# A change to a kernel

A Trainium2 kernel in raw Bass. Each change is traced through the code before it is run; then its result is given, and at the end why.

## The inputs

From the reference program:

~~~python
D_MODEL = 1024
BATCH = 1
SEQ = 256
DEPTH = 2
CONV_CH = D_MODEL // 2
CONV_WIDTH = 31
NSA_HEADS = 8
NSA_KV_HEADS = 2
HEAD_DIM = (D_MODEL // 2) // NSA_HEADS
CMP_BLOCK = 32
CMP_STRIDE = 16
CMP_HIDDEN = 256
SEL_BLOCK = 64
SEL_TOP_N = 16
WINDOW = 512
Q_BLOCK = 128
FORCE_SCORE = 1e4
SHORT_CONV_WIDTH = 3
MEM_LEN = 256
XA_HEADS = 4
XA_HEAD_DIM = D_MODEL // XA_HEADS
N_GROUPS = 4
EXPERTS_PER_GROUP = 8
N_EXPERTS = N_GROUPS * EXPERTS_PER_GROUP
EXPERT_HIDDEN = D_MODEL // 2
EXPERT_TOP_K = 2
DISPATCH_ROWS = 256
DN_ALPHA = (2 * DEPTH) ** 0.25
DN_BETA = (8 * DEPTH) ** -0.25
LN_EPS = 1e-5
NEG_INF = -1e30
KV_COLS = NSA_KV_HEADS * HEAD_DIM
EVEN_SPLIT_SIZES = (CONV_CH, CONV_CH, NSA_HEADS * HEAD_DIM, KV_COLS, KV_COLS, KV_COLS, KV_COLS, KV_COLS, KV_COLS, 3 * NSA_HEADS)
EVEN_IN_COLS = sum(EVEN_SPLIT_SIZES)
kernel_name = 'hybrid_conformer_nsa_shortconv_hmoe'
~~~

The reference program's inputs, by name, type and shape:

~~~text
x: float32 [1, 256, 1024]
mem: float32 [1, 256, 1024]
mem_wk: float32 [1024, 1024]
mem_wv: float32 [1024, 1024]
ev_w_in: float32 [1, 1024, 2328]
ev_conv_w: float32 [1, 31, 512]
ev_conv_b: float32 [1, 512]
ev_cnorm_g: float32 [1, 512]
ev_cnorm_b: float32 [1, 512]
ev_cmp_pe_k: float32 [1, 32, 64]
ev_cmp_w1_k: float32 [1, 2048, 256]
ev_cmp_w2_k: float32 [1, 256, 64]
ev_cmp_pe_v: float32 [1, 32, 64]
ev_cmp_w1_v: float32 [1, 2048, 256]
ev_cmp_w2_v: float32 [1, 256, 64]
ev_w_out: float32 [1, 1024, 1024]
od_w_in: float32 [1, 1024, 3072]
od_conv_w: float32 [1, 3, 1024]
od_w_out: float32 [1, 1024, 1024]
ln_mix_g: float32 [2, 1024]
ln_mix_b: float32 [2, 1024]
xa_wq: float32 [2, 1024, 1024]
xa_wo: float32 [2, 1024, 1024]
ln_xa_g: float32 [2, 1024]
ln_xa_b: float32 [2, 1024]
moe_wg: float32 [2, 1024, 4]
moe_bg: float32 [2, 4]
moe_we: float32 [2, 1024, 4, 8]
moe_be: float32 [2, 4, 8]
moe_w1: float32 [2, 32, 1024, 512]
moe_w3: float32 [2, 32, 1024, 512]
moe_w2: float32 [2, 32, 512, 1024]
ln_ffn_g: float32 [2, 1024]
ln_ffn_b: float32 [2, 1024]
~~~

## The kernel

This version passes the check below. Parts that the changes do not touch are left out, as marked.

~~~python
# ... lines 1 to 3 stand in the diff
F32 = mybir.dt.float32
BF16 = mybir.dt.bfloat16
U32 = mybir.dt.uint32
I32 = mybir.dt.int32
ACT = mybir.ActivationFunctionType
ALU = mybir.AluOpType
AX = mybir.AxisListType.X
P = 128
D = 1024
S = 256
TT = S // P
KC = D // P
DEPTH = 2
CONV_CH = D // 2
CC = CONV_CH // P
TAPS = 31
PAD = TAPS - 1
# ... lines 21 to 23 left out
NCMP = (S - 32) // CMP_STRIDE + 1
XH = 4
NG = 4
EPG = 8
NE = NG * EPG
CAP = 32
# ... lines 30 to 37 stand in the diff
GELU_A = 0.044715
GELU_B = 0.7978845608028654
LN_COUNT = 3 * DEPTH
C_CB, C_CG, C_CN, C_OD, C_PK, C_PV, C_ALL = 0, 4, 8, 12, 36, 52, 68
class Steps:
    def __init__(self, eng, sem):
        self.eng, self.sem, self.n = eng, sem, 0
    def mark(self, ins):
        ins.then_inc(self.sem, 1)
        self.n += 1
        return self.n
    def wait(self, n=None):
        self.eng.wait_ge(self.sem, self.n if n is None else n)
    def do(self, ins):
        self.mark(ins)
        self.wait()
def program(nc, T, out):
    ctx = ExitStack()
    with ctx:
        def sb(name, shape, dt=F32):
            return ctx.enter_context(nc.sbuf_tensor(name, shape, dt))
# ... lines 59 to 80 stand in the diff
        pcT = sb("pcT", [16, 2, S])
        k_cmpT = sb("k_cmpT", [P, 2, 16])
        v_cmp = sb("v_cmp", [16, 2, HD])
# ... lines 84 to 87 left out
        scr = sb("scr", [P, 2, S])
        ident = sb("ident", [P, P])
        tri = sb("tri", [P, P])
        ones = sb("ones", [P, P])
        onesc = sb("onesc", [P, P])
        causal = sb("causal", [P, P])
        causal16 = sb("causal16", [P, P], BF16)
        ident16 = sb("ident16", [P, P], BF16)
        cmask = sb("cmask", [P, TT, 16])
# ... lines 97 to 107 stand in the diff
        wr = sb("wr", [P, DEPTH, KC, NG + NE])
        rbias = sb("rbias", [P, DEPTH, NG + NE])
        lg = sb("lg", [P, TT, NG + NE])
# ... lines 111 to 116 left out
        etmp = sb("etmp", [P, TT, NG, EPG])
        e01 = sb("e01", [P, 2, TT, EPG])
        rs = sb("rs", [P, 8, TT])
# ... lines 120 to 128 stand in the diff
            for names, sizes in shapes:
                n = 1
                for x_ in sizes:
                    n *= x_
                v_ = flat[:, at:at + n]
                at += n
                if len(sizes) > 1:
# ... lines 136 to 159 stand in the diff
        x_loaded = sem("x_loaded")
        mem_loaded = sem("mem_loaded")
        rows_loaded = sem("rows_loaded")
# ... lines 163 to 193 left out
        xT_half = sem("xT_half")
        gexp_in = sem("gexp_in")
        gexp = sem("gexp")
# ... lines 197 to 205 stand in the diff
                self.hid_done = sem(f"{name}_hid_done")
                self.tanh_done = sem(f"{name}_tanh_done")
                self.glu_done = sem(f"{name}_glu_done")
                self.hidden_ready = sem(f"{name}_hidden_ready")
                self.hidT_ready = sem(f"{name}_hidT_ready")
                self.comb_done = sem(f"{name}_comb_done")
                self.comb_ready = sem(f"{name}_comb_ready")
                self.y_done = sem(f"{name}_y_done")
                self.y_ready = sem(f"{name}_y_ready")
                self.scattered = sem(f"{name}_scattered")
                self.disp_built = sem(f"{name}_disp_built")
# ... lines 217 to 230 stand in the diff
        def claim(pe, key, bank=None):
            b = rotation[0] if bank is None else bank
            if bank is None:
                rotation[0] = (b + 1) % 8
            if fills[b]:
                pe.wait_ge(bank_drained[b], fills[b])
# ... lines 237 to 239 left out
        def filled(ins, key):
            ins.then_inc(bank_filled[bank_of[key][0]], 1)
        def wait_filled(eng, key):
            b, n = bank_of[key]
            eng.wait_ge(bank_filled[b], n)
            return banks[b]
        def drained(ins, key):
            ins.then_inc(bank_drained[bank_of[key][0]], 1)
# ... lines 248 to 268 stand in the diff
                slot_last[s] = (weights_used, len(order))
                sp.dma_start(dst_view(ring[:, s, :]), src).then_inc(loaded[s], 16)
            def load_cols(key, w, c0, n=512):
# ... lines 272 to 276 left out
            sp.dma_start(x[:, :, :], T["x"][0].rearrange("(t p) d -> p t d", p=P)).then_inc(x_loaded, 16)
            load_cols("av", T["ev_w_in"][0], 0)
            load_cols("ag", T["ev_w_in"][0], 512)
            sp.dma_start(rows1[0:TAPS * CC, :], T["ev_conv_w"][0].rearrange("j (c p) -> (j c) p", p=P)).then_inc(rows_loaded, 16)
            for c, n in ((C_CB, "ev_conv_b"), (C_CG, "ev_cnorm_g"), (C_CN, "ev_cnorm_b")):
                sp.dma_start(rows2[c:c + CC, :], T[n][0].rearrange("(c p) -> c p", p=P)).then_inc(rows_loaded, 16)
            sp.dma_start(rows2[C_OD:C_OD + 24, :], T["od_conv_w"][0].rearrange("j (c p) -> (j c) p", p=P)).then_inc(rows_loaded, 16)
            for c, n in ((C_PK, "ev_cmp_pe_k"), (C_PV, "ev_cmp_pe_v")):
                sp.dma_start(rows2[c:c + 16, :], T[n][0].rearrange("(j l) d -> j (l d)", l=2)).then_inc(rows_loaded, 16)
            sp.dma_start(gb[:, :, :], T["mem"][0].rearrange("(t p) d -> p t d", p=P)).then_inc(mem_loaded, 16)
# ... lines 287 to 290 left out
            load_cols("mk1", T["mem_wk"], 512)
            for b, n in enumerate(("ev_cmp_w1_k", "ev_cmp_w1_v")):
                load(f"c{b}", lambda r: r.rearrange("p (j n) -> p j n", j=16),
# ... lines 294 to 303 stand in the diff
                    load_out("wo_mix0b", T["ev_w_out"][0], 512)
                else:
                    for h in range(2):
                        for part, c0 in (("c", D), ("h", 2 * D), ("b", 0)):
                            load_cols(f"od_{part}{h}", T["od_w_in"][0], c0 + 512 * h)
                    load_out("wo_mix1a", T["od_w_out"][0], 0)
                    load_out("wo_mix1b", T["od_w_out"][0], 512)
                for h in range(2):
# ... lines 312 to 342 stand in the diff
            sp.wait_ge(stored, 16 * TT)
        @block.tensor
        def _(pe):
            mm = nc.tensor.matmul
            used = [0]
            def release(ins, key):
                assert order[used[0]] == key, (order[used[0]], key)
                used[0] += 1
                ins.then_inc(weights_used, 1)
            def keep_warm(ps, n):
                for _ in range(n):
                    mm(ps[:, :], zero16[:, 0:P], zero16[:, :], start=True, stop=True)
            def transposed(key, src):
                for t in range(TT):
                    for h in range(2):
                        ps = claim(pe, (key, t, h))
                        if key[0] == "n" and h == 0:
                            if t == 1 or key[1] % 3 == 2:
                                keep_warm(ps, (20, 10)[t])
                            pe.wait_ge(n_ready, 2 * key[1] + t + 1)
# ... lines 363 to 580 left out
            for L in range(DEPTH):
# ... lines 582 to 646 left out
                    xattend(h)
                    if h > 0:
                        xweigh(h - 1)
# ... lines 650 to 655 stand in the diff
                for t in range(TT):
                    for h in range(2):
                        wait_drained(pe, (("n", 3 * L + 1), t, h))
# ... lines 659 to 666 left out
                ps = claim(pe, ("pos", L))
                keep_warm(ps, 15)
# ... lines 669 to 683 stand in the diff
                        for q in range(Q):
                            w = D // Q
# ... lines 686 to 692 stand in the diff
                                     start=(k == 0), stop=(k == KC - 1))
                    ins.then_inc((fam.w1_used, fam.hid_done)[m], 1)
                def turn(fam, dg):
                    for t in range(TT):
# ... lines 697 to 703 stand in the diff
                            ins = mm(bY[qs[q], 0:n], hidT[:, c, :], w[:, c, q * n:(q + 1) * n], start=(c == 0), stop=(c == 3))
                    ins.then_inc(fam.y_done, 1)
                def scatter(fam, cb, yy):
                    for t in range(TT):
                        for q in range(Q):
                            n = D // Q
# ... lines 710 to 768 stand in the diff
                if L + 1 < DEPTH:
                    transposed(("n", 3 * L + 2), x)
        def gain_bias(eng, ops, st, i, t):
            eng.wait_ge(gb_loaded, 32 * (i + 1))
            if i < LN_COUNT - 1:
                for h in range(2):
                    wait_filled(eng, (("n", i), t, h))
            else:
                eng.wait_ge(n_ready, 2 * i + t + 1)
            st.do(ops.tensor_tensor(x[:, t, :], x[:, t, :], gb[:, 0, :], ALU.mult))
            ops.tensor_tensor(x[:, t, :], x[:, t, :], gb[:, 1, :], ALU.add).then_inc(x_ready[t], 1)
        def norm_dve(st, v, i):
            if i == 0:
                v.wait_ge(small_loaded, 16 * 12)
            def stats(t):
                if i:
                    v.wait_ge(x_ready[t], i)
                for h in range(2):
# ... lines 787 to 797 left out
                    else:
                        key = ("f", i, t, h)
# ... lines 800 to 809 left out
            def to_xT(t):
# ... lines 811 to 813 left out
                pv = ps[:, :].rearrange("p (k s) -> p k s", k=4)
# ... lines 815 to 838 left out
        def _(v):
            st = Steps(v, dve_step)
            tt, ts, stt, cp = nc.vector.tensor_tensor, nc.vector.tensor_scalar, nc.vector.scalar_tensor_tensor, nc.vector.tensor_copy
# ... lines 842 to 872 left out
            base = st.n
# ... lines 874 to 928 left out
            for r in range(2):
                ps = wait_filled(v, ("sc", r))
                for t in range(TT):
                    sv = ps[:, t * 64:(t + 1) * 64].rearrange("p (c n) -> p c n", n=16)[:, :, 0:NCMP]
                    pv = pc[:, t, :, :].rearrange("p (c r) n -> p r c n", r=2)[:, r, :, 0:NCMP]
# ... lines 934 to 964 left out
            def soft_out(h, t):
# ... lines 966 to 971 left out
                pv = prob[:, h % 2, t, 0:2 * n].rearrange("p (b k) -> p b k", b=2)
# ... lines 973 to 985 left out
            for L in range(DEPTH):
# ... lines 987 to 1005 left out
                def x_out(h):
# ... lines 1007 to 1010 left out
                    pv = prob[:, h % 2, :, 0:S]
                    tt(pv, pv, s2.unsqueeze(2).to_broadcast([P, 2, S]), ALU.mult).then_inc(prob_ready, 1)
                x_in(0)
                for h in range(XH):
# ... lines 1015 to 1018 left out
                    drained(cp(probT[:, h % 2, 0, :, :], ps[:, :].rearrange("p (m s) -> p m s", m=2)), ("xp", L, h))
# ... lines 1020 to 1022 left out
                drained(tt(lg[:, :, :], ps[:, 0:128].rearrange("p (t n) -> p t n", t=TT)[:, :, 0:NG + NE],
# ... lines 1024 to 1031 left out
                st.mark(ts(rs[:, 0, :], top[:, :, 0, 0], -1.0, None, ALU.mult))
                st.wait()
                cp(topf[:, :, 0, :], topi[:, :, 0, :]).then_inc(gexp_in, 1)
# ... lines 1035 to 1040 stand in the diff
                st.wait()
                for t in range(TT):
                    st.mark(nc.vector.tensor_reduce(esel[:, t, :], etmp[:, t, :, :].rearrange("p g e -> p e g"), AX, ALU.add))
# ... lines 1044 to 1050 left out
                tt(rs[:, 2, :], top[:, :, 1, 1], top[:, :, 1, 0], ALU.subtract).then_inc(eexp_in, 1)
# ... lines 1052 to 1058 left out
                for t in range(TT):
                    ins = tt(mk[:, t, :, :], ohg[:, t, :].unsqueeze(2).to_broadcast([P, NG, EPG]),
                             esel[:, t, :].unsqueeze(1).to_broadcast([P, NG, EPG]), ALU.mult)
# ... lines 1062 to 1075 stand in the diff
                    stt(out=glu, in0=th, scalar=1.0, in1=banks[5][:, 0:P], op0=ALU.add, op1=ALU.mult).then_inc(fam.glu_done, 1)
                def glu_out(fam):
# ... lines 1078 to 1090 stand in the diff
                st.do(tt(rs[:, 4, :], rs[:, 4, :], rs[:, 1, :], ALU.mult))
                st.do(nc.vector.reciprocal(rs[:, 4, :], rs[:, 4, :]))
                st.do(tt(rs[:, 5, :], rs[:, 4, :], rs[:, 3, :], ALU.mult))
# ... lines 1094 to 1096 left out
                v.wait_ge(mask_ready, L + 1)
                st.do(tt(esel[:, :, :], e01[:, 0, :, :], e01[:, 1, :, :], ALU.add))
                for t in range(TT):
# ... lines 1100 to 1170 stand in the diff
            st = Steps(a, act_step)
            act, cp = nc.scalar.activation, nc.scalar.copy
            for t in range(TT):
                ps = wait_filled(a, (("x",), t, 0))
                drained(cp(xT[:, 0:4, t * P:(t + 1) * P], ps[:, :].rearrange("p (k s) -> p k s", k=4)), (("x",), t, 0))
            for c in range(CC):
# ... lines 1177 to 1179 left out
                act(scr[:, c % 2, :], ps[:, S:2 * S], ACT.Tanh, scale=0.5).then_inc(sig_ready, 1)
            for t in range(TT):
                ps = wait_filled(a, (("mem",), t, 0))
                drained(cp(memT[:, 0:4, t * P:(t + 1) * P], ps[:, :].rearrange("p (k s) -> p k s", k=4)), (("mem",), t, 0))
            a.wait_ge(consts_ready, 2)
            cp(causal16[:, :], causal[:, :])
            cp(ident16[:, :], ident[:, :]).then_inc(masks16_ready, 1)
            for j in range(2):
                ps = wait_filled(a, ("q", j))
                drained(nc.scalar.mul(qT[:, 2 * j:2 * j + 2, :], ps[:, :].rearrange("p (c s) -> p c s", c=2), HD ** -0.5), ("q", j))
            ps = wait_filled(a, ("z",))
            zp = ps[:, :].rearrange("p (b s) -> p b s", b=2)
            for g in range(2):
                gg = slice(g * HD, (g + 1) * HD)
                cp(z[0:HD, :, g, :], zp[gg, :, :]).then_inc(z_ready, 1)
# ... lines 1195 to 1257 left out
            for L in range(DEPTH):
# ... lines 1259 to 1278 left out
                def evac_xo(h):
                    ps = wait_filled(a, ("xo", L, h))
                    drained(cp(oT[:, 2 * h:2 * h + 2, :], ps[:, :].rearrange("p (c s) -> p c s", c=2)), ("xo", L, h))
# ... lines 1282 to 1297 left out
                def first_half(fam, n1):
                    a.wait_ge(fam.w1_used, n1)
                    act(th, banks[5][:, 0:P], ACT.Tanh, scale=0.5).then_inc(fam.tanh_done, 1)
                def second_half(fam, n1, cb, yy):
                    a.wait_ge(fam.comb_done, n1)
# ... lines 1303 to 1324 stand in the diff
        def _(g):
            st = Steps(g, pool_step)
            ms, sel = nc.gpsimd.memset, nc.gpsimd.affine_select
            st.do(ms(ident[:, :], 0.0))
            sel(out=ident[:, :], in_=ident[:, :], compare_op=ALU.not_equal, fill=1.0, base=0,
                pattern=[[-1, P]], channel_multiplier=1).then_inc(consts_ready, 1)
# ... lines 1331 to 1338 left out
            for m in range(2):
                for s, n in enumerate(("ln_mix", "ln_xa", "ln_ffn")):
                    dst = lngT[:, :, m, :].rearrange("p (l s) k -> p s l k", s=3)[:, s, :, :]
                    g.dma_start(dst, T[f"{n}_{'gb'[m]}"].rearrange("l (p k) -> p l k", k=KC)).then_inc(small_loaded, 16)
            g.dma_start(rbias[:, :, 0:NG], T["moe_bg"].unsqueeze(0).to_broadcast([P, DEPTH, NG])).then_inc(bias_loaded, 16)
            g.dma_start(rbias[:, :, NG:NG + NE], T["moe_be"].rearrange("l g e -> l (g e)").unsqueeze(0).to_broadcast([P, DEPTH, NE])).then_inc(bias_loaded, 16)
            ms(ones[:, :], 1.0)
# ... lines 1346 to 1354 stand in the diff
            st.do(ms(cbias[:, :, :], 0.0))
            sel(out=tri[:, :], in_=tri[:, :], compare_op=ALU.is_gt, fill=0.0, base=0, pattern=[[1, P]], channel_multiplier=-1)
            sel(out=causal[:, :], in_=causal[:, :], compare_op=ALU.is_ge, fill=NEG, base=0, pattern=[[-1, P]], channel_multiplier=1)
            pat = [[P, TT], [-CMP_STRIDE, 16]]
            sel(out=cmask[:, :, :], in_=cmask[:, :, :], compare_op=ALU.is_ge, fill=0.0, base=-31, pattern=pat, channel_multiplier=1)
            sel(out=cbias[:, :, :], in_=cbias[:, :, :], compare_op=ALU.is_ge, fill=NEG, base=-31, pattern=pat, channel_multiplier=1).then_inc(consts_ready, 1)
            def load_gb(i):
                n = ("ln_mix", "ln_xa", "ln_ffn")[i % 3]
                for m in range(2):
                    g.dma_start(gb[:, m, :], T[f"{n}_{'gb'[m]}"][i // 3:i // 3 + 1, :].to_broadcast([P, D])).then_inc(gb_loaded, 16)
# ... lines 1365 to 1396 left out
~~~

## The check

Each version is built for the chip and then run in the instruction-level simulator with its race detector on. The run must end, and the outputs must be finite and agree with the reference within bounds. A version can fail by a data race, a semaphore race, a deadlock, NaN or inf, wrong values, a read of memory that it has not written, or a refusal by the build. The simulator fills memory that was never written with NaN and refuses most reads of bytes that still belong to an earlier tile.

## Change 1, to the kernel above

~~~diff
--- before.py
+++ after.py
@@ -1,3 +1,4 @@
+import math
 from contextlib import ExitStack
 import concourse.bass as bass
 from concourse import mybir
@@ -30,8 +31,10 @@
 Q = 4
 ROUNDS = S // CAP
 RING = 6
-SETS = RING // 3
-TURNS = NE // SETS
+SLOTS = 9
+SETS = 3
+TURNS = (NE + SETS - 1) // SETS
+UNITS = NE + TT * S // CAP
 ALPHA = (2 * DEPTH) ** 0.25
 EPS = 1e-5
 NEG = -1e30
@@ -59,22 +62,27 @@
         def sem(name):
             return ctx.enter_context(nc.semaphore(name))
         ring = sb("ring", [P, RING, 4096])
+        extra = []
+        def views(name, *shapes):
+            sizes = [math.prod(d) for d in shapes]
+            region = sb(name, [P, max(4096, sum(sizes))])
+            extra.append(region)
+            found, at = [], 0
+            for dims, n in zip(shapes, sizes):
+                names = " ".join("abcd"[:len(dims)])
+                found.append(region[:, at:at + n].rearrange(f"p ({names}) -> p {names}", **dict(zip("abcd", dims))))
+                at += n
+            return found
+        qT, aT, kT, blocks = views("slot6", (CC, S), (CC, PAD + S), (2, 2 * S), (2, 16, 2, 16))
+        prob, probT = views("slot7", (2, 2, 2 * S), (2, 2, TT, S))
         x = sb("x", [P, TT, D])
         xT = sb("xT", [P, KC, S])
-        memT = sb("memT", [P, KC, S])
+        memT, oT = views("slot8", (KC, S), (KC, S))
         qxT = memT
-        oT = sb("oT", [P, KC, S])
         mem_kT = sb("mem_kT", [P, KC, S])
         mem_v = sb("mem_v", [P, TT, D])
         gb = sb("gb", [P, 2, D])
-        qT = sb("qT", [P, CC, S])
-        aT = sb("aT", [P, CC, PAD + S])
-        kT = sb("kT", [P, 2, 2 * S])
-        xgT = kT[:, :, :].rearrange("p a b -> p (a b)")[:, 0:KC * CAP].rearrange("p (k s) -> p k s", k=KC)
-        blocks = sb("blocks", [P, 2, 16, 2, 16])
         v_sb = sb("v_sb", [P, TT, 2, P])
-        prob = sb("prob", [P, 2, 2, 2 * S])
-        probT = sb("probT", [P, 2, 2, TT, S])
         z = prob[:, 0:1, :, :].rearrange("p o a (b s) -> p (o a) b s", b=2)
         ghid, gtmp = probT[0:64, 0, 0, 0, :], probT[0:64, 0, 0, 1, :]
         pc = sb("pc", [P, TT, HEADS, 16])
@@ -97,11 +105,11 @@
         cbias = sb("cbias", [P, TT, 16])
         zero16 = sb("zero16", [P, 512], BF16)
         half = sb("half", [P, TT])
-        iota = sb("iota", [P, CAP])
+        iota = sb("iota", [P, S + 1])
         eps = sb("eps", [P, 1])
-        round_caps = sb("round_caps", [P, ROUNDS - 1])
-        rows1 = sb("rows1", [P, P])
-        rows2 = sb("rows2", [C_ALL, P])
+        round_caps = sb("round_caps", [P, ROUNDS])
+        u = sb("u", [P, S])
+        rows1, rows2 = u[:, 0:P], u[0:C_ALL, P:2 * P]
         cw = sb("cw", [P, TAPS * CC])
         cols = sb("cols", [P, C_ALL])
         lngT = sb("lngT", [P, LN_COUNT, 2, KC])
@@ -120,9 +128,9 @@
         mask = sb("mask", [P, TT, NE])
         place = sb("place", [P, TT, NE])
         gate = sb("gate", [P, TT, NE])
-        counts = sb("counts", [P, 4, NE])
-        rounds = sb("rounds", [P, NE, 2], I32)
-        shifted = sb("shifted", [P, TT, 1])
+        beyond = sb("beyond", [NE, ROUNDS])
+        units_of = sb("units_of", [NE, 1])
+        units = sb("units", [1, DEPTH, 2, NE + 1], I32)
         def carve(t, shapes):
             flat = t[:].rearrange({3: "p a b -> p (a b)", 4: "p a b c -> p (a b c)", 5: "p a b c d -> p (a b c d)"}[len(t.shape)])
             at, found = 0, []
@@ -136,24 +144,20 @@
                     v_ = v_.rearrange(f"p ({names}) -> p {names}", **dict(zip(names.split(), sizes)))
                 found.append(v_)
             return found
-        hid, hidT, th, glu = carve(probT, [("n", (P,)), ("c s", (4, CAP)), ("n", (P,)), ("n", (P,))])
-        y, comb, disp, dispg = carve(prob, [
+        xgT, hid, hidT, th, glu, y, comb, disp, dispg = carve(xT, [
+            ("k s", (KC, CAP)),
+            ("n", (P,)), ("c s", (4, CAP)), ("n", (P,)), ("n", (P,)),
             ("n", (D // Q,)),
             ("n", (S,)),
             ("t s", (TT, CAP)),
             ("t q s", (TT, Q, CAP))])
-        more_disp, more_dispg = carve(blocks, [("t s", (TT, CAP)), ("t q s", (TT, Q, CAP))])
-        (more_xgT,) = carve(qT, [("k s", (KC, CAP))])
-        (more_y,) = carve(aT, [("n", (D // Q,))])
-        more_comb = scr[:, 0, :]
-        u = sb("u", [P, S])
         bn = sb("bn", [P, TT, 2, 6])
         mv = sb("mv", [P, TT, 2])
         rstd = sb("rstd", [P, TT, 1])
         esum = sb("esum", [P, TT, NG])
         vare = sb("vare", [P, TT, 1])
         banks = [ctx.enter_context(nc.psum_tensor(f"bank{i}", [P, 512], F32)) for i in range(8)]
-        loaded = [sem(f"loaded{i}") for i in range(RING)]
+        loaded = [sem(f"loaded{i}") for i in range(SLOTS)]
         weights_used = sem("weights_used")
         bank_filled = [sem(f"bank_filled{i}") for i in range(8)]
         bank_drained = [sem(f"bank_drained{i}") for i in range(8)]
@@ -197,9 +201,11 @@
         eexp_in = sem("eexp_in")
         eexp = sem("eexp")
         mask_ready = sem("mask_ready")
-        rounds_ready = sem("rounds_ready")
-        held_over = sem("held_over")
-        shift_done = [sem(f"shift_done{L}") for L in range(DEPTH)]
+        xa_done = sem("xa_done")
+        counted = sem("counted")
+        units_of_ready = sem("units_of_ready")
+        first_ready = sem("first_ready")
+        units_ready = sem("units_ready")
         class Family:
             def __init__(self, name):
                 self.w1_used = sem(f"{name}_w1_used")
@@ -217,14 +223,15 @@
                 self.disp_gated = sem(f"{name}_disp_gated")
                 self.gather_done = sem(f"{name}_gather_done")
                 self.gathered = sem(f"{name}_gathered")
-        main = Family("first")
-        over = [Family(f"more{L}") for L in range(DEPTH)]
-        slot_of, slot_uses, slot_last = {}, [0] * RING, [None] * RING
+        families = [Family(f"moe{L}") for L in range(DEPTH)]
+        slot_of, slot_uses, slot_last = {}, [0] * SLOTS, [None] * SLOTS
         order = []
         bank_of, fills, rotation = {}, [0] * 8, [0]
-        moe_base = []
+        moe_base, moe_slots = [], []
+        def slot_ap(s):
+            return ring[:, s, :] if s < RING else extra[s - RING][:, 0:4096]
         def slot(key):
-            return ring[:, slot_of[key][0], :]
+            return slot_ap(slot_of[key][0])
         def wait_loaded(eng, key):
             s, n = slot_of[key]
             eng.wait_ge(loaded[s], 16 * n)
@@ -248,21 +255,28 @@
         def wait_drained(eng, key):
             b, n = bank_of[key]
             eng.wait_ge(bank_drained[b], n)
-        def load_rounds(eng, e):
-            at_ = rounds[0:1, bass.ds(e, 1), :] if not isinstance(e, int) else rounds[0:1, e:e + 1, :]
-            n = eng.value_load(at_[:, 0, 0:1], min_val=0, max_val=ROUNDS - 1)
-            before = eng.value_load(at_[:, 0, 1:2], min_val=0, max_val=TT * S // CAP)
-            return n, before
+        def load_units(eng, L, e):
+            at_ = bass.ds(e, 1) if not isinstance(e, int) else slice(e, e + 1)
+            m = eng.value_load(units[0:1, L, 0, at_], min_val=0, max_val=ROUNDS)
+            first = eng.value_load(units[0:1, L, 1, at_], min_val=0, max_val=UNITS - 1)
+            return m, first
         block = ctx.enter_context(nc.Block())
         @block.sync
         def _(sp):
             at = [0]
+            def wait_free(s):
+                last = slot_last[s]
+                if last is None:
+                    return
+                if len(last) == 2:
+                    sp.wait_ge(last[0], last[1])
+                else:
+                    m, first = load_units(sp, last[1], last[2])
+                    sp.wait_ge(last[0], first + m)
             def load(key, dst_view, src):
                 s = at[0] % RING
                 at[0] += 1
-                last = slot_last[s]
-                if last is not None:
-                    sp.wait_ge(last[0], last[1])
+                wait_free(s)
                 slot_uses[s] += 1
                 slot_of[key] = (s, slot_uses[s])
                 order.append(key)
@@ -294,10 +308,10 @@
                      T[n][0].rearrange("(j p) n -> p j n", p=P))
             load_cols("mv0", T["mem_wv"], 0)
             load_cols("mv1", T["mem_wv"], 512)
-            PARTS = (("moe_w1", "w1_used"), ("moe_w3", "hid_done"), ("moe_w2", "y_done"))
-            def expert_weights(name, L, i, j):
-                w = T[name][L].rearrange("(i j) a b -> i j a b", j=SETS)[i, j]
-                return w.rearrange("(p k) n -> p (k n)", p=P)
+            PARTS = ("moe_w1", "moe_w3", "moe_w2")
+            def expert_weights(name, L, e):
+                at_ = bass.ds(e, 1) if not isinstance(e, int) else slice(e, e + 1)
+                return T[name][L][at_].rearrange("o (p k) n -> p (o k n)", p=P)
             for L in range(DEPTH):
                 if L == 0:
                     load_out("wo_mix0a", T["ev_w_out"][0], 0)
@@ -312,31 +326,38 @@
                     load_cols(f"xq{L}{h}", T["xa_wq"][L], 512 * h)
                 for h in range(2):
                     load_out(f"xo{L}{'ab'[h]}", T["xa_wo"][L], 512 * h)
-                for s in range(RING):
-                    if slot_last[s] is not None:
-                        sp.wait_ge(slot_last[s][0], slot_last[s][1])
-                    sp.dma_start(ring[:, s, :], expert_weights(PARTS[s % 3][0], L, 0, s // 3)).then_inc(loaded[s], 16)
+                free = [(at[0] + k) % RING for k in range(RING)]
+                slots = ((free[0], free[1], 6), (free[2], free[3], 7), (free[4], free[5], 8))
+                moe_slots.append(slots)
                 moe_base.append(list(slot_uses))
-                sp.wait_ge(rounds_ready, L + 1)
-                e0 = L * NE
-                with sp.Fori(1, TURNS) as i:
+                slot_last[6] = (weights_used, order.index(f"wo_mix{L}b") + 1)
+                slot_last[7] = (xa_done, L + 1)
+                slot_last[8] = (weights_used, order.index(f"xo{L}b") + 1)
+                for j in range(SETS):
+                    for m_ in range(3):
+                        s = slots[j][m_]
+                        wait_free(s)
+                        sp.dma_start(slot_ap(s), expert_weights(PARTS[m_], L, j)).then_inc(loaded[s], 16)
+                fam = families[L]
+                used_up = (fam.w1_used, fam.hid_done, fam.y_done)
+                def next_expert(e, j):
+                    m, first = load_units(sp, L, e)
+                    for m_ in range(3):
+                        s = slots[j][m_]
+                        sp.wait_ge(used_up[m_], first + m)
+                        sp.dma_start(slot_ap(s), expert_weights(PARTS[m_], L, e + SETS)).then_inc(loaded[s], 16)
+                sp.wait_ge(units_ready, L + 1)
+                with sp.Fori(0, TURNS - 2) as i:
                     for j in range(SETS):
-                        n, before = load_rounds(sp, i * SETS + (j - SETS))
-                        for m in range(3):
-                            with sp.If(n > 0):
-                                sp.wait_ge((over[L].w1_used, over[L].hid_done, over[L].y_done)[m], before + n)
-                                sp.sem_inc(held_over, 1)
-                            sp.wait_ge((main.w1_used, main.hid_done, main.y_done)[m], i * SETS + (e0 + j - SETS + 1))
-                            sp.dma_start(ring[:, 3 * j + m, :], expert_weights(PARTS[m][0], L, i, j)).then_inc(loaded[3 * j + m], 16)
-                for j in range(SETS):
-                    n, before = load_rounds(sp, NE - SETS + j)
-                    with sp.If(n > 0):
-                        sp.wait_ge(over[L].scattered, before + n)
-                        sp.sem_inc(held_over, 1)
-                for s in range(RING):
-                    slot_uses[s] += TURNS
-                    slot_last[s] = ((main.w1_used, main.hid_done, main.y_done)[s % 3], e0 + NE - SETS + s // 3 + 1)
-                at[0] = 0
+                        next_expert(i * SETS + j, j)
+                for e in range((TURNS - 2) * SETS, NE - SETS):
+                    next_expert(e, e % SETS)
+                for e in range(NE - SETS, NE):
+                    for m_ in range(3):
+                        s = slots[e % SETS][m_]
+                        slot_uses[s] += e // SETS + 1
+                        slot_last[s] = (used_up[m_], L, e)
+                at[0] = slots[(NE - SETS) % SETS][0]
             for t in reversed(range(TT)):
                 sp.wait_ge(x_ready[t], LN_COUNT)
                 sp.dma_start(out[0, t * P:(t + 1) * P, :], x[:, t, :]).then_inc(stored, 16)
@@ -650,6 +671,7 @@
                 xweigh(XH - 1)
                 for h in range(XH):
                     wait_drained(pe, ("xo", L, h))
+                pe.nop().then_inc(xa_done, 1)
                 out_projection(f"xo{L}", 3 * L + 1)
                 transposed(("n", 3 * L + 1), x)
                 ps = claim(pe, ("lg", L))
@@ -669,15 +691,17 @@
                 pe.wait_ge(mask_ready, L + 1)
                 mm(ps[:, 0:NE], tri[:, :], mask[:, 0, :], start=True, stop=True)
                 mm(ps[:, NE:2 * NE], tri[:, :], mask[:, 1, :], start=True, stop=False)
-                mm(ps[:, NE:2 * NE], ones[:, :], mask[:, 0, :], start=False, stop=True)
-                mm(ps[:, 64:64 + NE], ones[:, :], mask[:, 0, :], start=True, stop=False)
-                filled(mm(ps[:, 64:64 + NE], ones[:, :], mask[:, 1, :], start=False, stop=True), ("pos", L))
+                filled(mm(ps[:, NE:2 * NE], ones[:, :], mask[:, 0, :], start=False, stop=True), ("pos", L))
+                bX, b1, b3, bY = banks[4:8]
                 pe.wait_ge(bank_drained[7], fills[7])
-                keep_warm(banks[7], 6)
-                for b in range(4, 7):
+                for t in range(TT):
+                    ins = mm(bY[0:NE, 0:ROUNDS], mask[:, t, :], ones[:, 0:ROUNDS], start=(t == 0), stop=(t == TT - 1))
+                ins.then_inc(counted, 1)
+                for b in (5, 6):
                     pe.wait_ge(bank_drained[b], fills[b])
+                keep_warm(banks[6], 4)
+                pe.wait_ge(bank_drained[4], fills[4])
                 rotation[0] = 4
-                bX, b1, b3, bY = banks[4:8]
                 qs = [slice(q * CAP, (q + 1) * CAP) for q in range(Q)]
                 def gather(fam, d):
                     for t in range(TT):
@@ -686,7 +710,7 @@
                             ins = mm(bX[qs[q], 0:w], d[:, t, :], x[:, t, q * w:(q + 1) * w], start=(t == 0), stop=(t == TT - 1))
                     ins.then_inc(fam.gather_done, 1)
                 def hidden(fam, m, slot_, xg):
-                    w = ring[:, slot_, :].rearrange("p (k n) -> p k n", k=KC)
+                    w = slot_ap(slot_).rearrange("p (k n) -> p k n", k=KC)
                     for k in range(KC):
                         for q in range(Q):
                             ins = mm((b1, b3)[m][qs[q], 0:P], xg[:, k, :], w[:, k, q * P:(q + 1) * P],
@@ -697,7 +721,7 @@
                         ins = nc.tensor.transpose(bY[:, S + t * P:S + (t + 1) * P], dg[:, t, :, :].rearrange("p q s -> p (q s)"), ident[:, :])
                     ins.then_inc(fam.comb_done, 1)
                 def results(fam, slot_):
-                    w = ring[:, slot_, :].rearrange("p (c n) -> p c n", c=4)
+                    w = slot_ap(slot_).rearrange("p (c n) -> p c n", c=4)
                     n = D // Q
                     for c in range(4):
                         for q in range(Q):
@@ -710,59 +734,43 @@
                             ins = mm(acc[q][:, t * n:(t + 1) * n], cb[qs[q], t * P:(t + 1) * P], yy[qs[q], :],
                                      start=False, stop=False, skip_group_check=True)
                     ins.then_inc(fam.scattered, 1)
-                e0 = L * NE
+                fam = families[L]
                 for t in range(TT):
                     pe.wait_ge(x_ready[t], 3 * L + 2)
-                pe.wait_ge(main.disp_built, e0 + 1)
-                gather(main, disp)
-                def expert(i, j, last):
-                    e = i * SETS + j
-                    n1 = i * SETS + (e0 + j + 1)
-                    ready = [(i + (moe_base[L][3 * j + m] + 1)) * 16 for m in range(3)]
-                    pe.wait_ge(main.gathered, n1)
-                    pe.wait_ge(loaded[3 * j], ready[0])
-                    hidden(main, 0, 3 * j, xgT)
-                    pe.wait_ge(loaded[3 * j + 1], ready[1])
-                    hidden(main, 1, 3 * j + 1, xgT)
-                    pe.wait_ge(main.disp_gated, n1)
-                    turn(main, dispg)
-                    if not last:
-                        pe.wait_ge(main.disp_built, n1 + 1)
-                        gather(main, disp)
-                    pe.wait_ge(loaded[3 * j + 2], ready[2])
-                    pe.wait_ge(main.comb_ready, n1)
-                    pe.wait_ge(main.hidT_ready, n1)
-                    results(main, 3 * j + 2)
-                    pe.wait_ge(main.y_ready, n1)
-                    scatter(main, comb, y)
-                    pe.wait_ge(rounds_ready, L + 1)
-                    n, before = load_rounds(pe, e)
-                    with pe.If(n > 0):
-                        with pe.Fori(0, ROUNDS - 1) as r:
-                            with pe.If(n > r):
-                                fam = over[L]
-                                k1 = before + r + 1
-                                if not last:
-                                    pe.wait_ge(main.gathered, n1 + 1)
-                                pe.wait_ge(fam.disp_built, k1)
-                                gather(fam, more_disp)
-                                pe.wait_ge(fam.gathered, k1)
-                                hidden(fam, 0, 3 * j, more_xgT)
-                                hidden(fam, 1, 3 * j + 1, more_xgT)
-                                pe.wait_ge(fam.disp_gated, k1)
-                                turn(fam, more_dispg)
-                                pe.wait_ge(fam.comb_ready, k1)
-                                pe.wait_ge(fam.hidT_ready, k1)
-                                results(fam, 3 * j + 2)
-                                pe.wait_ge(fam.y_ready, k1)
-                                scatter(fam, more_comb, more_y)
+                pe.wait_ge(fam.disp_built, 1)
+                gather(fam, disp)
+                pe.wait_ge(units_of_ready, L + 1)
+                mm(bY[0:1, 64:64 + NE], units_of[:, :], ident[0:NE, 0:NE], start=True, stop=True)
+                mm(bY[0:1, 64 + NE:64 + 2 * NE], units_of[:, :], tri[0:NE, 0:NE], start=True, stop=True).then_inc(first_ready, 1)
+                pe.wait_ge(units_ready, L + 1)
+                def unit(s, ready, n):
+                    pe.wait_ge(fam.gathered, n)
+                    pe.wait_ge(loaded[s[0]], ready[0])
+                    hidden(fam, 0, s[0], xgT)
+                    pe.wait_ge(loaded[s[1]], ready[1])
+                    hidden(fam, 1, s[1], xgT)
+                    pe.wait_ge(fam.disp_gated, n)
+                    turn(fam, dispg)
+                    pe.wait_ge(fam.disp_built, n + 1)
+                    gather(fam, disp)
+                    pe.wait_ge(loaded[s[2]], ready[2])
+                    pe.wait_ge(fam.comb_ready, n)
+                    pe.wait_ge(fam.hidT_ready, n)
+                    results(fam, s[2])
+                    pe.wait_ge(fam.y_ready, n)
+                    scatter(fam, comb, y)
+                with nc.Fori(0, TURNS, engines=[pe.engine], head_slot={pe.engine: 0}) as i:
+                    for j in range(SETS):
+                        m, first = load_units(pe, L, i * SETS + j)
+                        s_ = moe_slots[L][j]
+                        ready = [(i + (moe_base[L][s_[k]] + 1)) * 16 for k in range(3)]
+                        with pe.Fori(0, ROUNDS // 2) as ra:
+                            with pe.If(m > ra * 2):
+                                with pe.Fori(0, 2) as rb:
+                                    with pe.If(m > ra * 2 + rb):
+                                        unit(s_, ready, first + ra * 2 + rb + 1)
+                                    pe.nop()
                             pe.nop()
-                        pe.nop()
-                with pe.Fori(0, TURNS - 1) as i:
-                    for j in range(SETS):
-                        expert(i, j, False)
-                for j in range(SETS):
-                    expert(TURNS - 1, j, j == SETS - 1)
                 for q in range(Q):
                     filled(mm(acc[q][:, :], zero16[:, 0:P], zero16[:, :], start=False, stop=True, skip_group_check=True),
                            ("f", 3 * L + 2, q))
@@ -1035,6 +1043,7 @@
                 v.wait_ge(gexp_in, L + 1)
                 st.do(tt(ohg[:, :, :], iota[:, 0:NG].unsqueeze(1).to_broadcast([P, TT, NG]),
                          topf[:, :, 0, 0:1].to_broadcast([P, TT, NG]), ALU.is_equal))
+                fam = families[L]
                 ev = lg[:, :, NG:NG + NE].rearrange("p t (g e) -> p t g e", g=NG)
                 for t in range(TT):
                     st.mark(tt(etmp[:, t, :, :], ev[:, t, :, :], ohg[:, t, :].unsqueeze(2).to_broadcast([P, NG, EPG]), ALU.mult))
@@ -1062,14 +1071,15 @@
                     if t == 0:
                         st.mark(ins)
                 ins.then_inc(mask_ready, 1)
-                def place_of(t_, e):
+                def column(t_, e):
                     return t_[:, :, bass.ds(e, 1)] if not isinstance(e, int) else t_[:, :, e:e + 1]
-                def build(fam, d, places):
-                    return tt(d, iota[:, :].unsqueeze(1).to_broadcast([P, TT, CAP]),
-                              places.to_broadcast([P, TT, CAP]), ALU.is_equal).then_inc(fam.disp_built, 1)
-                def weight(fam, d, dg, e):
-                    tt(dg, d.unsqueeze(2).to_broadcast([P, TT, Q, CAP]),
-                       place_of(gate, e).unsqueeze(3).to_broadcast([P, TT, Q, CAP]), ALU.mult).then_inc(fam.disp_gated, 1)
+                def build(e, r):
+                    at_ = slice(1, 1 + CAP) if isinstance(r, int) else bass.ds(r * CAP + 1, CAP)
+                    tt(disp, iota[:, at_].unsqueeze(1).to_broadcast([P, TT, CAP]),
+                       column(place, e).to_broadcast([P, TT, CAP]), ALU.is_equal).then_inc(fam.disp_built, 1)
+                def weight(e):
+                    tt(dispg, disp.unsqueeze(2).to_broadcast([P, TT, Q, CAP]),
+                       column(gate, e).unsqueeze(3).to_broadcast([P, TT, Q, CAP]), ALU.mult).then_inc(fam.disp_gated, 1)
                 def take(fam, xg):
                     nc.vector.transpose(xg, banks[4][:, 0:S].rearrange("p (q k) -> p k q", k=KC)).then_inc(fam.gathered, 1)
                 def silu_in(fam):
@@ -1078,13 +1088,26 @@
                     stt(out=hid, in0=glu, scalar=0.5, in1=banks[6][:, 0:P], op0=ALU.mult, op1=ALU.mult).then_inc(fam.hidden_ready, 1)
                 def turn(fam):
                     nc.vector.transpose(hidT, hid.rearrange("p (q c) -> p c q", c=4)).then_inc(fam.hidT_ready, 1)
+                def elements(n):
+                    v.wait_ge(fam.tanh_done, n)
+                    silu_in(fam)
+                    v.wait_ge(fam.glu_done, n)
+                    v.wait_ge(fam.hid_done, n)
+                    glu_out(fam)
+                    v.wait_ge(fam.hidden_ready, n)
+                    turn(fam)
                 ps = wait_filled(v, ("pos", L))
                 pv = ps[:, 0:2 * NE].rearrange("p (t e) -> p t e", t=TT)
-                st.do(stt(out=place[:, :, 0:NE], in0=pv, scalar=1.0, in1=mask[:, :, :], op0=ALU.add, op1=ALU.mult))
-                st.do(ts(place[:, :, 0:NE], place[:, :, 0:NE], -1.0, None, ALU.add))
-                e0 = L * NE
-                build(main, disp, place_of(place, 0))
-                drained(cp(counts[:, 0, :], ps[:, 64:64 + NE]), ("pos", L))
+                drained(stt(out=place[:, :, :], in0=pv, scalar=1.0, in1=mask[:, :, :], op0=ALU.add, op1=ALU.mult), ("pos", L))
+                wait_drained(v, ("pos", L))
+                build(0, 0)
+                v.wait_ge(counted, L + 1)
+                st.do(tt(beyond[:, :], banks[7][0:NE, 0:ROUNDS], round_caps[0:NE, :], ALU.is_gt))
+                nc.vector.tensor_reduce(units_of[:, :], beyond[:, :], AX, ALU.add).then_inc(units_of_ready, 1)
+                v.wait_ge(fam.gather_done, 1)
+                take(fam, xgT)
+                v.wait_ge(first_ready, L + 1)
+                cp(units[0:1, L, :, 0:NE], banks[7][0:1, 64:64 + 2 * NE].rearrange("p (f e) -> p f e", f=2)).then_inc(units_ready, 1)
                 v.wait_ge(gexp, L + 1)
                 v.wait_ge(eexp, L + 1)
                 st.do(ts(rs[:, 4, :], rs[:, 3, :], 1.0, None, ALU.add))
@@ -1100,71 +1123,29 @@
                     st.mark(tt(gate[:, t, 0:NE].rearrange("p (g e) -> p g e", g=NG), ohg[:, t, :].unsqueeze(2).to_broadcast([P, NG, EPG]),
                                esel[:, t, :].unsqueeze(1).to_broadcast([P, NG, EPG]), ALU.mult))
                 st.wait()
-                v.wait_ge(main.disp_built, e0 + 1)
-                weight(main, disp, dispg, 0)
-                v.wait_ge(main.gather_done, e0 + 1)
-                take(main, xgT)
-                v.wait_ge(main.disp_gated, e0 + 1)
-                build(main, disp, place_of(place, 1))
-                wait_drained(v, ("pos", L))
-                st.do(ts(counts[:, 1, :], counts[:, 0, :], float(CAP), None, ALU.is_gt))
-                for r_ in range(2, ROUNDS):
-                    st.do(stt(out=counts[:, 1, :], in0=counts[:, 0, :], scalar=float(r_ * CAP), in1=counts[:, 1, :], op0=ALU.is_gt, op1=ALU.add))
-                st.do(nc.vector.tensor_copy(rounds[:, :, 0], counts[:, 1, :]))
-                a_, b_ = 1, 2
-                for step in (1, 2, 4, 8, 16):
-                    st.mark(cp(counts[:, b_, 0:step], counts[:, a_, 0:step]))
-                    st.do(tt(counts[:, b_, step:NE], counts[:, a_, step:NE], counts[:, a_, 0:NE - step], ALU.add))
-                    a_, b_ = b_, (3 if a_ == 1 else a_)
-                st.mark(nc.vector.memset(rounds[:, 0, 1:2], 0))
-                cp(rounds[:, 1:NE, 1], counts[:, a_, 0:NE - 1]).then_inc(rounds_ready, 1)
-                v.wait_ge(rounds_ready, L + 1)
-                def expert(i, j, left):
-                    e = i * SETS + j
-                    n1 = i * SETS + (e0 + j + 1)
-                    v.wait_ge(main.tanh_done, n1)
-                    silu_in(main)
-                    v.wait_ge(main.glu_done, n1)
-                    v.wait_ge(main.hid_done, n1)
-                    glu_out(main)
-                    v.wait_ge(main.hidden_ready, n1)
-                    turn(main)
-                    if left > 0:
-                        v.wait_ge(main.gather_done, n1 + 1)
-                        take(main, xgT)
-                        v.wait_ge(main.comb_done, n1)
-                        v.wait_ge(main.disp_built, n1 + 1)
-                        weight(main, disp, dispg, e + 1)
-                    if left > 1:
-                        v.wait_ge(main.disp_gated, n1 + 1)
-                        build(main, disp, place_of(place, e + 2))
-                    n, before = load_rounds(v, e)
-                    with v.If(n > 0):
-                        with v.Fori(0, ROUNDS - 1) as r:
-                            with v.If(n > r):
-                                fam = over[L]
-                                k1 = before + r + 1
-                                ts(shifted[:, :, :], place_of(place, e), round_caps[:, bass.ds(r, 1)], None, ALU.subtract).then_inc(shift_done[L], 1)
-                                v.wait_ge(shift_done[L], k1)
-                                build(fam, more_disp, shifted[:, :, :])
-                                v.wait_ge(fam.gather_done, k1)
-                                take(fam, more_xgT)
-                                v.wait_ge(fam.disp_built, k1)
-                                weight(fam, more_disp, more_dispg, e)
-                                v.wait_ge(fam.tanh_done, k1)
-                                silu_in(fam)
-                                v.wait_ge(fam.glu_done, k1)
-                                v.wait_ge(fam.hid_done, k1)
-                                glu_out(fam)
-                                v.wait_ge(fam.hidden_ready, k1)
-                                turn(fam)
-                            v.nop()
+                v.wait_ge(units_ready, L + 1)
+                with v.Fori(0, NE) as e:
+                    m, first = load_units(v, L, e)
+                    with v.Fori(0, ROUNDS // 2) as ra:
+                        with v.If(m > ra * 2):
+                            with v.Fori(0, 2) as rb:
+                                with v.If(m > ra * 2 + rb):
+                                    r = ra * 2 + rb
+                                    n = first + r
+                                    with v.If(n > 0):
+                                        v.wait_ge(fam.disp_gated, n)
+                                        build(e, r)
+                                        elements(n)
+                                        v.wait_ge(fam.comb_done, n)
+                                        v.wait_ge(fam.gather_done, n + 1)
+                                        take(fam, xgT)
+                                    v.nop()
+                                    v.wait_ge(fam.disp_built, n + 1)
+                                    weight(e)
+                                v.nop()
                         v.nop()
-                with v.Fori(0, TURNS - 1) as i:
-                    for j in range(SETS):
-                        expert(i, j, 2)
-                for j in range(SETS):
-                    expert(TURNS - 1, j, SETS - 1 - j)
+                m, first = load_units(v, L, NE - 1)
+                elements(first + m)
                 norm_dve(st, v, 3 * L + 2)
         @block.scalar
         def _(a):
@@ -1303,22 +1284,19 @@
                     cp(cb, banks[7][:, S:2 * S]).then_inc(fam.comb_ready, 1)
                     a.wait_ge(fam.y_done, n1)
                     cp(yy, banks[7][:, 0:D // Q]).then_inc(fam.y_ready, 1)
-                e0 = L * NE
-                with a.Fori(0, TURNS) as i:
-                    for j in range(SETS):
-                        n1 = i * SETS + (e0 + j + 1)
-                        first_half(main, n1)
-                        second_half(main, n1, comb, y)
-                        a.wait_ge(rounds_ready, L + 1)
-                        n, before = load_rounds(a, i * SETS + j)
-                        with a.If(n > 0):
-                            with a.Fori(0, ROUNDS - 1) as r:
-                                with a.If(n > r):
-                                    k1 = before + r + 1
-                                    first_half(over[L], k1)
-                                    second_half(over[L], k1, more_comb, more_y)
+                fam = families[L]
+                a.wait_ge(units_ready, L + 1)
+                with a.Fori(0, NE) as e:
+                    m, first = load_units(a, L, e)
+                    with a.Fori(0, ROUNDS // 2) as ra:
+                        with a.If(m > ra * 2):
+                            with a.Fori(0, 2) as rb:
+                                with a.If(m > ra * 2 + rb):
+                                    n = first + ra * 2 + rb + 1
+                                    first_half(fam, n)
+                                    second_half(fam, n, comb, y)
                                 a.nop()
-                            a.nop()
+                        a.nop()
                 if L + 1 < DEPTH:
                     norm_act(a, 3 * L + 2)
         @block.gpsimd
@@ -1346,9 +1324,10 @@
             ms(onesc[:, :], 1.0 / CONV_CH)
             ms(half[:, :], -0.5)
             ms(eps[:, :], EPS)
-            nc.gpsimd.iota(iota[:, :], pattern=[[1, CAP]], base=0, channel_multiplier=0, allow_small_or_imprecise_dtypes=True)
-            for r_ in range(1, ROUNDS):
-                ms(round_caps[:, r_ - 1:r_], float(r_ * CAP))
+            nc.gpsimd.iota(iota[:, :], pattern=[[1, S + 1]], base=0, channel_multiplier=0, allow_small_or_imprecise_dtypes=True)
+            for r_ in range(ROUNDS):
+                ms(round_caps[:, r_:r_ + 1], float(r_ * CAP) if r_ else -1.0)
+            ms(units[:, :, :, NE:NE + 1], 0)
             ms(tri[:, :], 1.0)
             ms(causal[:, :], 0.0)
             ms(cmask[:, :, :], 1.0)
~~~

### Trace

1. The hunks in order.
- Import and constants: SLOTS=9, SETS=3, TURNS=(32+2)//3=11, UNITS=32+16=48.
- `views` packs qT/aT/kT/blocks, prob/probT and memT/oT into slot6, slot7 and slot8.
- `iota` grows to 257 columns, `round_caps` to 8, and `rows1`/`rows2` become slices of `u`.
- `beyond`, `units_of` and `units` replace `counts`, `rounds` and `shifted`.
- The MoE scratch is carved from xT. The `more_*` buffers go.
- Semaphores xa_done, counted, units_of_ready, first_ready and units_ready are added, with one Family per layer.
- `load_units` replaces `load_rounds`.
- SP: `wait_free`, nine weight slots, `next_expert`.
- PE: xa_done nop, counts in bank 7, warm-up moved to bank 6, `slot_ap`, and a nested `unit` loop.
- DVE: new `build`, `weight`, `elements` and loop.
- ACT: a loop over units.
- GpSimd: iota, caps, and a zero in units column 32.

2. Space and views. slot6 holds 4*256 + 4*286 + 2*512 + 2*16*2*16 = 1024+1144+1024+1024 = 4216 words. slot7 holds 2048+2048 = 4096, and slot8 holds the same. The old separate tensors had the same sums. iota adds 900 bytes, while rows1 and rows2 give back 1024, and counts and rounds give back 768 against 528 for units. Growth is not positive by any meaningful amount. The xT carve takes 256+128+128+128+128+256+256+64+256 = 1600 words of 2048. This closes.

3. Does the xT carve overwrite xT while the router still reads it? `build(0, 0)` writes disp after `wait_filled(v, ("pos", L))`. That matmul follows `pe.wait_ge(mask_ready, L + 1)`, and the mask comes from lg, which DVE evacuated from the `("lg", L)` bank. The matmuls that fed lg are therefore complete. Gather reads x, not xT. Closed by the mask_ready chain.

4. Do the weight loads overwrite live activations? Slot 6 waits weights_used at `order.index(f"wo_mix{L}b") + 1`, the mixer's output projection. Slot 7 waits xa_done, whose nop follows `wait_drained(pe, ("xo", L, h))` for all heads. A nop's increment does not wait for matmuls in flight, but here the prob/probT readers are proven complete by the drained xo banks. Slot 8 waits for the release of `xo{L}b`, which reads oT. Where aT and the others are last read is partly left out; the printed waits show no overlap.

5. The unit counts. `beyond` compares counts with caps -1, 32, ..., 224. A count of 0 gives m=1, a count of 32 gives 1, a count of 33 gives 2, and 256 gives 8. ROUNDS=8 bounds m. With `tri[k, e]` equal to 1 for e > k, the second small matmul gives the exclusive prefix, so first(0)=0. If every expert has m=1, then first(31)=31 and N = first(31)+m = 32; in general N is the total.

6. Bank 7. The counting matmuls complete before DVE reads, by `counted`. PE writes columns 64 to 127 only after units_of_ready, attached to the reduce that follows `st.do` of the PSUM read. PE's next bank 7 write waits units_ready, attached to the copy out. ACT also waits units_ready first. No collision appears. units_of is [32,1] in SBUF, used as a stationary operand with a 32-row moving operand, which is legal in shape.

7. SP loads. Initial loads cover experts 0, 1, 2. The Fori gives i=0..8, e=0..26, loading 3..29; the static tail e=27,28 loads 30,31. `wait_ge(used_up[m_], first + m)` waits for the last unit of e. Uses: e=29 gives 10, e=30 and 31 give 11. PE waits `(i + base + 1) * 16`, so expert 31 at i=10, j=1 needs base+11. These agree. PE's i=10, j=2 reads units column 32, which the GpSimd memset zeroes, so no unit runs there.

8. DVE indexing. `bass.ds(r * CAP + 1, CAP)` for r=7 spans 225..256, inside 257 columns. Places are one-based and non-members are 0, so they match no slot. This closes.

9. The disp handshake, first trips. DVE: `build(0, 0)` brings disp_built to 1. PE waits 1 and gathers; gather_done=1. DVE takes; gathered=1. In the DVE loop, e=0, r=0 gives n=0, the `v.If(n > 0)` is skipped, disp_built 1 is met, and `weight(0)` brings disp_gated to 1. PE `unit(..., 1)` runs both hidden passes and turn, then waits `disp_built, n + 1` = 2. DVE's n=1 trip waits disp_gated 1 and builds, giving disp_built=2. PE gathers (gather_done=2). DVE runs `elements(1)`, waits comb_done 1 and gather_done 2, and takes (gathered=2).

10. A middle trip, n=16: DVE builds, giving 17. PE's unit 16 waits for 17. These agree. DVE does not hold up PE here, since its build precedes `elements(16)`.

11. The last trip. Does anything supply the build that PE's final unit waits for? DVE's n runs over 0..N-1; trips 1..N-1 build once each. With the build before the loop that is 1 + (N-1) = N. For N=32, the last DVE trip is n=31: disp_built becomes 32, take raises gathered to 32, weight raises disp_gated to 32. After the loop comes only `elements(first + m)` = `elements(32)`, which touches tanh_done, glu_done, hid_done, hidden_ready and hidT_ready. It contains no build.

12. PE's last unit has n = first + r + 1 = N = 32. Its waits gathered 32, loaded, and disp_gated 32 are met. `turn` runs. Next comes `pe.wait_ge(fam.disp_built, n + 1)`, that is 33. The only increment of disp_built is in `build`. The old PE code guarded this wait with `if not last:`; the new `unit` has no condition. The families are per layer, so layer 1 cannot add to layer 0's semaphore.

13. Could DVE reach another build regardless? After `elements(N)` DVE enters `norm_dve(st, v, 3 * L + 2)`, whose residual input is the `("f", 3 * L + 2, q)` fills. PE issues those only after the unit loop. ACT, in its last `second_half`, waits y_done N, which PE's `results` after the blocked wait would raise. Layer 1's builds lie beyond all of this. The wait on 33 therefore never passes, for any N, because the excess is exactly one whatever the routing.

14. Other places. ACT's loop visits units 1..N with the same n, and th in `first_half` is ordered by DVE's elements through PE's gathered chain. `rows1`/`rows2` in `u` depend on reads left out; nothing printed shows an overlap. Dynamic weight slices keep e within 0..31. The builder's view of `head_slot` cannot be judged from the lines; the Trainium skill does not say.

15. Weighing. The printed accesses up to the end of layer 0's experts are ordered, and the missing disp_built increment is certain on every schedule. Layer 0's last unit should stop PE one build short, with DVE, ACT and SP's output path stuck behind it. The forecast is a hang; an unseen build refusal or a race in lines left out is the remaining risk.

Verdict before the run: it deadlocks (chance of passing: 4 in 100).

### Result

The version deadlocked.

~~~text
DeadlockException: Deadlock detected!
simulate(): machine quiescent with 43 timeline(s) still parked — deadlock:
  core 0 I-2064: parked on SemWait { wait: SyncWait { sync_type: semaphore, id: 183, ant_name: Some("moe0_disp_built"), wait_mode: sem_ge_reg, wait_value: None, wait_reg: Some("PE_tmp_2061") }, receive_overhead_ns: 29 }
  core 0 I-432: parked on SemWait { wait: SyncWait { sync_type: semaphore, id: 109, ant_name: Some("weights_used"), wait_mode: sem_ge_imm, wait_value: Some(18), wait_reg: None }, receive_overhead_ns: 0 }
  core 0 I-4355: parked on SemWait { wait: SyncWait { sync_type: semaphore, id: 110, ant_name: Some("bank_filled0"), wait_mode: sem_ge_imm, wait_value: Some(14), wait_reg: None }, receive_overhead_ns: 7 }
[cut]
~~~

## Trying a fix

Steps 11 to 13 found it: `moe0_disp_built`, on register `PE_tmp_2061`, is the last `unit`'s wait for N + 1 against N builds. The stalls at `weights_used` 18 and `bank_filled0` 14 likely follow; the cut hides the rest. One closing DVE build supplies the count, keeping `unit` uniform.

~~~diff
--- before.py
+++ after.py
@@ -1146,4 +1146,6 @@
                         v.nop()
                 m, first = load_units(v, L, NE - 1)
+                v.wait_ge(fam.disp_gated, first + m)
+                build(0, 0)
                 elements(first + m)
                 norm_dve(st, v, 3 * L + 2)
~~~

The closing build raises disp_built to N + 1. The last trip's `gather_done` wait and the new `disp_gated` wait cover both readers of `disp`. PE's spare gather fills `bX` after `gathered` N, no one takes it, and the "f" fills follow it, so later writes of x and xT stay ordered. The surplus `gather_done` count meets no wait. Layer 1 has not run yet, and a race in its left-out lines is the main risk. Chance of passing: 83 in 100.

The patched version passed the check.

The pass confirms that both layers' expert loops now end and that the outputs agree with the reference; the patched version was not run on a chip. The patch cures the fault: PE's last wait gets a real build, and the nested loop, slots and unit counts all stay. It costs one build and one gather per layer whose result no one takes.

## Why change 1 failed

The deciding rule comes from the code: a wait for at least a count passes only if its producer can make that many increments without first needing what follows the wait.

The old kernel kept `if not last:` around this wait and its gather, and DVE built the next dispatch only under `left > 1`, so the two counts matched at the end of each layer. A chip would stop too (not run): the Trainium skill lists unsatisfiable semaphore waits as a cause of hangs.

The trace in hindsight. The verdict was right. Steps 11 and 12 decided it, and step 13 showed that no later build can come first. Recounted: 1 + (N-1) = N, 32 against 33 for N = 32; the xT carve takes 1600 of 2048 words; experts 3..29 and then 30, 31 are loaded. Steps 4 and 14 rested partly on left-out lines, and step 14 left `head_slot` open. The patched version passes with those parts unchanged, so the check accepts them; that settles nothing about the chip.

To carry over. When a prefetching loop is rewritten and its last-trip guard goes, count the producer's increments against the consumer's final wait, including any increments made before the loop and after it.
